# Output projection: the Winograd left operands of the first block pair stay in SBUF, with new homes for the output parts and gains, and residual rows that load after `W01`

A Trainium2 kernel in Tile, reviewed for correctness before it was run.

## The reference

~~~python
import jax, jax.numpy as jnp
from jax import lax
import numpy as np
D_MODEL = 2048
BATCH = 1
SEQ = 512
DEPTH = 2
CHUNK = 64
D_MIX = D_MODEL
D_GLA = D_MIX // 2
D_ATT = D_MIX - D_GLA
GLA_HEADS = 4
GLA_DK = D_GLA // 2 // GLA_HEADS
GLA_DV = D_GLA // GLA_HEADS
GLA_KW = GLA_HEADS * GLA_DK
GLA_GATE_RANK = 16
GLA_TAU = 16.0
ATT_HEADS = 8
ATT_HD = D_ATT // ATT_HEADS
LEFT_CHUNKS = 8
BAND = (LEFT_CHUNKS + 1) * CHUNK
REL_CLIP = 128
N_REL = 2 * REL_CLIP + 1
EPS = 1e-6
SPLIT_SIZES = (GLA_KW, GLA_KW, D_GLA, D_GLA, GLA_GATE_RANK, D_ATT, D_ATT, D_ATT, D_ATT)
D_IN = GLA_KW * 2 + D_GLA * 2 + GLA_GATE_RANK + D_ATT * 4
kernel_name = "hymba_gla_chunkattn_sandwich"
def rmsnorm(x, g):
    xf = x.astype(jnp.float32)
    y = xf * lax.rsqrt(jnp.mean(xf * xf, axis=-1, keepdims=True) + EPS) * g.astype(jnp.float32)
    return y.astype(x.dtype)
def split_columns(z):
    points = []
    acc = 0
    for s in SPLIT_SIZES[:-1]:
        acc += s
        points.append(acc)
    return jnp.split(z, points, axis=-1)
def gla_chunk_causal(q, k, v, log_a):
    out_dtype = v.dtype
    B, S, H, DK = q.shape
    DV = v.shape[-1]
    nc = S // CHUNK
    qf = q.astype(jnp.float32).reshape(B, nc, CHUNK, H, DK) * (DK ** -0.5)
    kf = k.astype(jnp.float32).reshape(B, nc, CHUNK, H, DK)
    vf = v.astype(jnp.float32).reshape(B, nc, CHUNK, H, DV)
    L = jnp.cumsum(log_a.astype(jnp.float32).reshape(B, nc, CHUNK, H, DK), axis=2)
    L_end = L[:, :, -1]
    k_dec = kf * jnp.exp(L_end[:, :, None] - L)
    U = jnp.einsum('bnchk,bnchv->bnhkv', k_dec, vf)
    A = jnp.exp(L_end)
    def step(state, inp):
        a, u = inp
        new = a[..., None] * state + u
        return new, new
    init = jnp.zeros((B, H, DK, DV), jnp.float32)
    _, states = lax.scan(step, init, (jnp.swapaxes(A, 0, 1), jnp.swapaxes(U, 0, 1)))
    states = jnp.swapaxes(states, 0, 1)
    o = jnp.einsum('bnchk,bnhkv->bnchv', qf, states)
    return o.reshape(B, S, H, DV).astype(out_dtype)
def chunk_band_attention(q, k, v, rel_bias):
    B, S, H, D = q.shape
    nc = S // CHUNK
    qc = q.reshape(B, nc, CHUNK, H, D)
    pad = ((0, 0), (LEFT_CHUNKS * CHUNK, 0), (0, 0), (0, 0))
    kp = jnp.pad(k, pad).reshape(B, nc + LEFT_CHUNKS, CHUNK, H, D)
    vp = jnp.pad(v, pad).reshape(B, nc + LEFT_CHUNKS, CHUNK, H, D)
    band_idx = jnp.arange(nc)[:, None] + jnp.arange(LEFT_CHUNKS + 1)[None, :]
    kb = kp[:, band_idx].reshape(B, nc, BAND, H, D)
    vb = vp[:, band_idx].reshape(B, nc, BAND, H, D)
    scores = jnp.einsum('bnqhd,bnkhd->bnhqk', qc, kb,
                        preferred_element_type=jnp.float32) * (D ** -0.5)
    qi = jnp.arange(CHUNK)[:, None] + LEFT_CHUNKS * CHUNK
    kj = jnp.arange(BAND)[None, :]
    rel = jnp.clip(qi - kj, -REL_CLIP, REL_CLIP) + REL_CLIP
    bias = rel_bias.astype(jnp.float32)[:, rel]
    key_chunk = band_idx - LEFT_CHUNKS
    valid = jnp.repeat(key_chunk >= 0, CHUNK, axis=1)
    scores = jnp.where(valid[None, :, None, None, :], scores + bias[None, None], -jnp.inf)
    p = jax.nn.softmax(scores, axis=-1).astype(v.dtype)
    o = jnp.einsum('bnhqk,bnkhd->bnqhd', p, vb)
    return o.reshape(B, S, H, D)
def hybrid_layer(x, w_in, w_out, g_pre, g_post, w_alpha, b_alpha, g_gla, g_att, rel_bias):
    B, S, _ = x.shape
    h = rmsnorm(x, g_pre)
    z = h @ w_in
    gq, gk, gv, gg, ga, aq, ak, av, ag = split_columns(z)
    log_a = jax.nn.log_sigmoid((ga @ w_alpha + b_alpha).astype(jnp.float32)) / GLA_TAU
    o_gla = gla_chunk_causal(gq.reshape(B, S, GLA_HEADS, GLA_DK),
                             gk.reshape(B, S, GLA_HEADS, GLA_DK),
                             gv.reshape(B, S, GLA_HEADS, GLA_DV),
                             log_a.reshape(B, S, GLA_HEADS, GLA_DK))
    o_gla = rmsnorm(o_gla, g_gla.reshape(GLA_HEADS, GLA_DV)).reshape(B, S, D_GLA)
    o_gla = o_gla * jax.nn.silu(gg)
    o_att = chunk_band_attention(aq.reshape(B, S, ATT_HEADS, ATT_HD),
                                 ak.reshape(B, S, ATT_HEADS, ATT_HD),
                                 av.reshape(B, S, ATT_HEADS, ATT_HD), rel_bias)
    o_att = rmsnorm(o_att, g_att.reshape(ATT_HEADS, ATT_HD)).reshape(B, S, D_ATT)
    o_att = o_att * jax.nn.silu(ag)
    y = jnp.concatenate([o_gla, o_att], axis=-1) @ w_out
    return x + rmsnorm(y, g_post)
def setup_inputs(seed: int = 0) -> dict:
    key = jax.random.key(seed)
    ks = jax.random.split(key, 10)
    x = jax.random.normal(ks[0], (BATCH, SEQ, D_MODEL), jnp.float32)
    w_in = jax.random.normal(ks[1], (DEPTH, D_MODEL, D_IN), jnp.float32) * (D_MODEL ** -0.5)
    w_out = jax.random.normal(ks[2], (DEPTH, D_MIX, D_MODEL), jnp.float32) * (D_MIX ** -0.5)
    g_pre = 1.0 + 0.02 * jax.random.normal(ks[3], (DEPTH, D_MODEL), jnp.float32)
    g_post = 1.0 + 0.02 * jax.random.normal(ks[4], (DEPTH, D_MODEL), jnp.float32)
    w_alpha = jax.random.normal(ks[5], (DEPTH, GLA_GATE_RANK, GLA_KW), jnp.float32) * (GLA_GATE_RANK ** -0.5)
    b_alpha = 0.1 * jax.random.normal(ks[6], (DEPTH, GLA_KW), jnp.float32)
    g_gla = 1.0 + 0.02 * jax.random.normal(ks[7], (DEPTH, D_GLA), jnp.float32)
    g_att = 1.0 + 0.02 * jax.random.normal(ks[8], (DEPTH, D_ATT), jnp.float32)
    rel_bias = 0.1 * jax.random.normal(ks[9], (DEPTH, ATT_HEADS, N_REL), jnp.float32)
    return {"x": x, "w_in": w_in, "w_out": w_out, "g_pre": g_pre, "g_post": g_post,
            "w_alpha": w_alpha, "b_alpha": b_alpha, "g_gla": g_gla, "g_att": g_att,
            "rel_bias": rel_bias}
def reference(x, w_in, w_out, g_pre, g_post, w_alpha, b_alpha, g_gla, g_att, rel_bias):
    h = x
    for l in range(DEPTH):
        h = hybrid_layer(h, w_in[l], w_out[l], g_pre[l], g_post[l], w_alpha[l], b_alpha[l],
                         g_gla[l], g_att[l], rel_bias[l])
    return h
_drawn_inputs = setup_inputs
def setup_inputs(seed=0):
    import zlib
    import numpy as np
    out = dict(_drawn_inputs(seed))
    spreads = {}
    factors = {}
    for name, (base, spread) in spreads.items():
        noise = np.random.default_rng([zlib.crc32(name.encode()), seed]).standard_normal(out[name].shape)
        drawn = base * np.exp(spread * noise) if base else spread * noise
        out[name] = __import__('jax').numpy.asarray(drawn.astype(out[name].dtype))
    for name, factor in factors.items():
        out[name] = (out[name] * factor).astype(out[name].dtype)
    return out
~~~

## The kernel before

This version passed the check below.

Parts that the change does not touch are left out, as marked.

~~~python
from contextlib import ExitStack, nullcontext
import concourse.bass as bass
import concourse.tile as tile
from concourse import mybir
from concourse._compat import with_exitstack
F32 = mybir.dt.float32
F32R = mybir.dt.float32r
BF16 = mybir.dt.bfloat16
AF = mybir.ActivationFunctionType
ALU = mybir.AluOpType
PSUM = bass.MemoryType.PSUM
DRAM = bass.MemoryType.DRAM
P = 128
L = 2
S = 512
D = 2048
W = 512
NT = S // P
KT = D // P
NCH = KT // 2
NB_IN = 14
NB = NB_IN + D // W
EPS = 1e-6
QS = 128 ** -0.5
NEG = -3.0e38
(AG0, AG1, GG0, GG1, GK, GQ, GV0, GV1, AV0, QK01, QK23, AV1, QK45, QK67) = range(NB_IN)
@with_exitstack
def hybrid_trunk(
    ctx: ExitStack,
    tc: tile.TileContext,
    x: bass.AP,
    xT: bass.AP,
# ... lines 33 to 40 left out
):
    nc = tc.nc
    cpool = ctx.enter_context(tc.tile_pool(name="cpool", bufs=1))
    slots = ctx.enter_context(tc.tile_pool(name="slots", bufs=1))
    ring = ctx.enter_context(tc.tile_pool(name="ring", bufs=4))
    tmp = ctx.enter_context(tc.tile_pool(name="tmp", bufs=8))
    small = ctx.enter_context(tc.tile_pool(name="small", bufs=6))
    ps_mm = ctx.enter_context(tc.tile_pool(name="ps_mm", bufs=4, space=PSUM))
    ps_ax = ctx.enter_context(tc.tile_pool(name="ps_ax", bufs=4, space=PSUM))
    dpool = ctx.enter_context(tc.tile_pool(name="dpool", bufs=1, space=DRAM))
# ... lines 51 to 53 left out
    serial = [0]
    def nm(s):
        serial[0] += 1
        return f"{s}_{serial[0]}"
    def slot(tag, shape, dtype=F32):
        return slots.tile([P] + shape, dtype, tag=tag, name=nm(tag))
    def rtile(tag, shape=(2, W), dtype=F32, bufs=4):
        return ring.tile([P] + list(shape), dtype, tag=tag, name=nm(tag), bufs=bufs)
    def t2(shape=(512,), dtype=F32):
        return tmp.tile([P] + list(shape), dtype, tag="t2", name=nm("t2"))
    def ev():
        return tmp.tile([P, 512], F32, tag="ev", name=nm("ev"), bufs=6)
    def sgt(shape):
        return tmp.tile([P] + shape, F32, tag="sg", name=nm("sg"), bufs=2)
    def sm(cols, tag="sm", bufs=None):
        return small.tile([P, cols], F32, tag=tag, name=nm(tag), **({"bufs": bufs} if bufs else {}))
    def aux():
        return ps_ax.tile([P, 512], F32, tag="ax", name=nm("ax"))
    def dram(shape, name):
        return dpool.tile(shape, F32, tag=name, name=name)
    x_mid = dram([S, D], "x_mid")
    sg_d = [dram([S, 1024], f"sg{l}") for l in range(L)]
    sa_d = [{(n, c): dram([P, 1024], f"{n}{l}{c}") for n in ("S1", "S2", "S3", "S4", "A22") for c in range(4)} for l in range(L)]
    so_d = [{(n, c): dram([P, 1024], f"o{n}{l}{c}") for n in ("S1", "S2", "S3", "S4") for c in range(4)} for l in range(L)]
    oa_d = [{(h, c): dram([P, 1024], f"oa{l}{h}{c}") for h in range(2) for c in range(4)} for l in range(L)]
    of_att = [[dram([P, 2, 512], f"fa{l}{c}") for c in range(4)] for l in range(L)]
    fac_d = [dram([P, 1024], f"fac{l}") for l in range(L)]
    def flat(t):
        return t.bitcast(F32).rearrange("p a b -> p (a b)")
    def split(hi, lo, src):
        nc.scalar.copy(hi, src)
        return nc.vector.tensor_tensor(out=lo, in0=src, in1=hi.bitcast(F32), op=ALU.subtract).ins
    def split_scaled(hi, lo, src, scale):
        nc.scalar.activation(hi, src, AF.Copy, scale=scale)
        nc.vector.scalar_tensor_tensor(
            out=lo, in0=src, scalar=scale, in1=hi.bitcast(F32), op0=ALU.mult, op1=ALU.subtract
        )
    gcol = cpool.tile([P, L * 2 * KT], F32, tag="gcol", name="gcol")
    cst = cpool.tile([P, 3 * P + 2], F32, tag="cst", name="cst")
# ... lines 93 to 95 left out
    mhalf = cpool.tile([P, 4], F32, tag="mhalf", name="mhalf")
    later = cpool.tile([P, P], F32R, tag="later", name="later")
    CO = (0, 4, 1, 5, 2, 6, 3, 7)
    OO = (5, 4, 7, 6, 2, 3, 0, 1)
    OL = (2, 3, 0, 1, 4, 5, 6, 7)
    PAIRS = ((AV0, AV1), (QK01, QK23), (QK45, QK67), (GK, GQ), (GV0, GV1), (GG0, GG1))
    W01, W23 = (NB_IN, NB_IN + 1), (NB_IN + 2, NB_IN + 3)
    OC = (2, 3, 0, 1)
    def order(text):
        return [("P" + z[0], int(z[1])) for z in text.split()]
    PROD = order("10 11 50 12 51 13 52 53 60 61 30 62 63 31 70 32 71 33 72 73 20 21 40 22 41 23 42 43")
    PROD_END = order("10 20 11 21 12 22 13 23 50 51 60 52 61 53 62 63 30 31 32 33 70 71 72 73 40 41 42 43")
    PROD_OUT = order("10 20 11 21 12 13 50 51 60 61 22 23 52 53 62 63 30 31 32 33 70 71 72 73 40 41 42 43")
    LEFT = {"P5": "S1", "P6": "S2", "P3": "S4", "P7": "S3", "P4": "A22"}
    last_cast = [None]
    class Job:
        def __init__(self, l, kind, c, b0, b1=None, pair=None):
            self.l, self.kind, self.c, self.b0, self.b1, self.pair = l, kind, c, b0, b1, pair
            self.a = None
        def fetch(self, tile_, blk, c):
            src = w[self.l, blk, c].rearrange("p (k n) -> p k n", k=2)
            if self is stream[0]:
                for kk in range(2):
                    nc.sync.dma_start(first_tokens(kk), xT[c].rearrange("p (k n) -> p k n", k=2)[:, kk, :])
# ... lines 120 to 123 left out
        def load(self):
            k, c, p, b0, b1 = self.kind, self.c, self.pair, self.b0, self.b1
            end = b0 >= NB_IN and k != "std"
            if end:
                c = OC[c]
            top, bottom = (c + 4, c) if end else (c, c + 4)
            if k == "std":
                self.raw = self.fetch(rtile("raw"), b0, c)
            elif k == "P1":
                p["H", self.c] = self.fetch(rtile("H"), b0, top)
            elif k == "P5":
                p["r", self.c] = self.fetch(rtile("raw"), b1, top)
            elif k == "P6":
                p["r", self.c] = self.fetch(rtile("raw"), b1, bottom)
            elif k == "P7":
                p["r", self.c] = self.fetch(rtile("raw"), b0, top)
            elif k == "P2" or (k == "P4" and end):
                p["r", self.c] = self.fetch(rtile("raw"), b0, bottom)
            sums = (so_d if end else sa_d)[self.l]
            src = sums.get((LEFT.get(k), c))
            if src is not None and not (k == "P5" and b0 == AV0):
                until(lambda: k == "P4" or (id(sums), LEFT[k], c) in written)
                self.a = rtile("sa", (2, 512), F32R)
                nc.sync.dma_start(flat(self.a), src)
        def high(self):
            k, c, p = self.kind, self.c, self.pair
            if k == "std":
                src = self.raw
            else:
                h, r = p["H", c], p.get(("r", c))
                src = h if k in ("P1", "P5", "P6", "P4") else r
                if k in ("P5", "P6") or (k == "P4" and self.b0 >= NB_IN):
                    nc.vector.tensor_tensor(out=h, in0=h, in1=r, op=ALU.add)
                elif k == "P7":
                    nc.vector.tensor_tensor(out=r, in0=h, in1=r, op=ALU.subtract)
            self.src = src
            self.wh = rtile("wh", dtype=F32R)
            for z in self.parts():
                last_cast[0] = nc.scalar.copy(self.wh[:, z, :], src[:, z, :]).ins
        def parts(self):
            return (slice(0, 1), slice(1, 2)) if self is stream[0] else (slice(0, 2),)
        def low(self):
            self.wl = rtile("wl", dtype=F32R, bufs=3)
            for z in self.parts():
                nc.vector.tensor_tensor(
                    out=self.wl[:, z, :], in0=self.src[:, z, :], in1=self.wh[:, z, :].bitcast(F32), op=ALU.subtract
                )
            if self.kind == "P2" and self.b0 < NB_IN:
                h = self.pair["H", self.c]
                nc.vector.tensor_tensor(out=h, in0=h, in1=self.src, op=ALU.add)
    stream = []
    for l in range(L):
# ... lines 176 to 179 left out
        else:
            stream += [Job(l, "std", c, b) for b in (AG0, AG1) for c in CO]
        for b0, b1 in PAIRS:
            pr = {}
            stream += [Job(l, k, c, b0, b1, pr) for k, c in PROD]
        for b0, b1 in (W01, W23) if l == L - 1 else (W01,):
            pr = {}
            stream += [Job(l, k, c, b0, b1, pr) for k, c in (PROD_OUT if b0 == NB_IN else PROD_END)]
        if l < L - 1:
            stream += [Job(l, "std", c, b) for half in range(2) for b in W23 for c in OL]
    done = {"load": 0, "high": 0, "low": 0}
    cursor = [0]
    def prepare(what, n):
        while done[what] < min(n, len(stream)):
            getattr(stream[done[what]], what)()
            done[what] += 1
    def take(l, blk, kind, c):
        i = cursor[0]
        job = stream[i]
        assert (job.l, job.b0, job.kind, job.c) == (l, blk, kind, c)
        for what in ("load", "high", "low"):
            prepare(what, i + 1)
        cursor[0] += 1
        return job
    def ahead():
        i = cursor[0]
        for what, n in (("load", 3), ("high", 3), ("low", 3), ("load", 4), ("high", 4), ("load", 5)):
            prepare(what, i + n)
    tasks = []
    delayed = []
    written = set()
    def pump(n):
        while n > 0 and (tasks or delayed):
            for entry in list(delayed):
                entry[0] -= 1
                if entry[0] <= 0:
                    delayed.remove(entry)
                    entry[1]()
            while tasks:
                try:
                    next(tasks[0])
                    break
                except StopIteration:
                    tasks.pop(0)
            n -= 1
    def until(cond):
        while not cond():
            assert tasks or delayed
            pump(1)
    def drain():
        while tasks or delayed:
            pump(1)
    class Pace:
        def __init__(self, rate, skip=0):
            self.rate, self.due, self.skip = rate, 0.0, skip
        def __call__(self):
            if self.skip > 0:
                self.skip -= 1
                return
            self.due += self.rate
            pump(int(self.due))
            self.due -= int(self.due)
    def std_gemm(l, blk, outs, chunks, operand, evac, rate=0.0, skip=0, lag=0):
        pss = {o: ps_mm.tile([P, W], F32, tag="mm", name=nm("mm")) for o in outs}
        pace = Pace(rate, skip)
        outs, n = list(outs), len(chunks)
        order = [(i, o) for i in range(n - lag) for o in outs]
        order += [(i, o) for o in outs for i in range(n - lag, n)]
        jobs = {}
        for i, o in order:
            c = chunks[i]
            if i not in jobs:
                jobs[i] = take(l, blk, "std", c)
            job = jobs[i]
            a = operand(o // 2, c)
            for kk in range(2):
                t = slice(kk * 256 + (o % 2) * P, kk * 256 + (o % 2 + 1) * P)
                ops = ((0, job.wh), (0, job.wl), (1, job.wh))
                for m, (part, rhs) in enumerate(ops):
                    nc.tensor.matmul(
                        pss[o], a(part, kk, o) if callable(a) else a[:, part, t], rhs[:, kk, :],
                        start=(i == 0 and kk == 0 and m == 0),
                        stop=(i == n - 1 and kk == 1 and m == 2),
                    )
            if o == outs[-1] and (i < n - lag or i == n - 1):
                ahead()
            if i == n - 1:
                evac(o, pss[o])
            pace()
    A = {}
    roles = ["XY", "YX"]
    def fast_gemm(l, pair, consume, rate=0.0, skip=0, feature_major=False, after=None, end=False, lag=0, ops=A):
        b0 = pair[0]
        acc = {n: [ps_mm.tile([P, W], F32, tag="mm", name=nm("mm")) for _ in range(2)] for n in roles[0]}
        roles.reverse()
        target = {"P1": "X", "P5": "Y", "P6": "X", "P3": "Y", "P7": "X", "P2": "Y", "P4": "X"}
        starts = ["P1", "P5", "P2"]
        if end:
            target.update(P2="Z", P4="Y")
            starts.append("P4")
        prod = (PROD_OUT if b0 == NB_IN else PROD_END) if end else PROD
        pace = Pace(rate, skip)
        keep = {}
        def copies(name, src):
            keep[name] = []
            for t in range(2):
                e = ev()
                nc.scalar.copy(e, src[t])
                keep[name].append(e)
        def combine(a, b, op, home):
            def f(dst=home):
                nc.vector.tensor_tensor(out=dst, in0=a, in1=b, op=op)
                return dst
            return f
        def finished(k, t):
            x_, y_ = acc["X"][t], acc["Y"][t]
            if k == "P3":
                consume(1, 0, t, None, combine(y_, keep["x"][t], ALU.subtract, keep["x"][t]))
            elif k == "P7":
                consume(1, 1, t, None, combine(keep["p5"][t], x_, ALU.subtract, keep["p5"][t]))
            elif k == "P2":
                consume(0, 0, t, None, combine(acc[target[k]][t], keep["p1"][t], ALU.add, keep["p1"][t]))
            elif k == "P4" and end:
                consume(0, 1, t, None, combine(y_, keep["x"][t], ALU.add, keep["x"][t]))
            elif k == "P4":
                consume(0, 1, t, x_, None)
        def matmuls(job, k, c, ts):
            a = job.a
            if a is None:
                key = {"P1": (0, 0, c), "P2": (1, 0, c), "P4": (1, 1, c), "P5": ("S1", c)}[k]
                until(lambda: key in ops)
                a = ops[key]
            out_ps = acc[target[k]]
            fresh = k in starts and c == 0
            for kk in range(2):
                if feature_major:
                    for ft in range(4):
                        f = slice(ft * P, (ft + 1) * P)
                        tok = slice(kk * 256, (kk + 1) * 256)
                        dst = out_ps[ft // 2][:, (ft % 2) * 256 : (ft % 2 + 1) * 256]
                        terms = ((job.wh, 0), (job.wh, 1), (job.wl, 0))
                        for m, (lhs, part) in enumerate(terms):
                            nc.tensor.matmul(
                                dst, lhs[:, kk, f], a[:, part, tok],
                                start=(fresh and kk == 0 and m == 0 and ft % 2 == 0),
                                stop=(c == 3 and kk == 1 and m == 2), skip_group_check=True,
                            )
                else:
                    for t in ts:
                        tok = slice(kk * 256 + t * P, kk * 256 + (t + 1) * P)
                        terms = ((0, job.wh), (0, job.wl), (1, job.wh))
                        for m, (part, rhs) in enumerate(terms):
                            nc.tensor.matmul(
                                out_ps[t], a[:, part, tok], rhs[:, kk, :],
                                start=(fresh and kk == 0 and m == 0),
                                stop=(c == 3 and kk == 1 and m == 2), skip_group_check=True,
                            )
        for k, c in prod:
            if k == "P2" and end and c == 0:
                acc["Z"] = [aux(), aux()]
            if lag and k == "P4" and c == 4 - lag:
                held = [take(l, b0, k, i) for i in range(c, 4)]
                for t in range(2):
                    for i in range(c, 4):
# ... lines 344 to 346 left out
                return
            job = take(l, b0, k, c)
            matmuls(job, k, c, range(2))
            ahead()
            if c == 3:
                if k == "P1":
                    copies("p1", acc["X"])
                elif k == "P5":
                    copies("p5", acc["Y"])
                elif k == "P6":
                    copies("x", acc["X"])
                else:
                    for t in range(2):
                        finished(k, t)
                    if k == "P7" and end:
                        copies("x", acc["X"])
            if after is not None:
                after(k, c)
            pace()
    def settled(src, comb):
        return src if comb is None else comb()
    def rsqrt(out_r, v):
        nc.gpsimd.tensor_tensor(out=out_r, in0=v, in1=mhalf[:, : v.shape[-1]], op=ALU.pow)
    def rms_scale(out_r, ms):
        v = sm(ms.shape[-1])
        nc.vector.tensor_scalar(out=v, in0=ms, scalar1=EPS, scalar2=None, op0=ALU.add)
        rsqrt(out_r, v)
    def square_sum(out_ss, pieces):
        n = len(pieces)
        ss = sm(5)
        nc.gpsimd.memset(ss[:, n : n + 1], EPS)
        for i, a in enumerate(pieces):
            j = t2((a.shape[-1],), BF16)
            nc.scalar.activation(j, a, AF.Square, scale=D ** -0.5, accum_out=ss[:, i : i + 1])
        nc.vector.tensor_reduce(out=out_ss, in_=ss[:, : n + 1], axis=mybir.AxisListType.X, op=ALU.add)
    A21 = ("g8", "g11", "g0", "g1")
    KEEP = ("g14", "g15", "g2", "g3")
    STAGE = ("g6", "g7", "g4", "g5", "g10")
    HOME = {("S1", c): tag for c, tag in enumerate(("g9", "g14", "g15", "g2"))}
    XS0 = (("g16", "g17"), ("g12", "g13"))
    XS1 = ("g9", "g10")
    def load_tokens(half, src, q):
        xs = []
        for j in range(2):
            t = 2 * half + j
# ... lines 392 to 395 left out
            else:
                row = [tmp.tile([P, 512], F32, tag=tag, name=nm(tag), bufs=2) for tag in ("bias", "bias", "sg", "sg")]
            o = 0
            for z in row:
                q.dma_start(z, src[t * P : (t + 1) * P, o : o + z.shape[-1]])
                o += z.shape[-1]
            xs.append(row)
        return xs
    def piece(row, c0, n):
        wd = row[0].shape[-1]
        return row[c0 // wd][:, c0 % wd : c0 % wd + n]
    full = {}
    def prep_half(l, half, xs):
        ss, r = sm(2), sm(2)
        for j in range(2):
            square_sum(ss[:, j : j + 1], xs[j])
            yield
        rsqrt(r, ss)
        for j in range(2):
            for z in xs[j]:
                nc.vector.tensor_scalar(out=z, in0=z, scalar1=r[:, j : j + 1], scalar2=None, op0=ALU.mult)
            yield
        base = l * 2 * KT
        h_end = next((i for i, z in enumerate(stream) if z.l == l - 1 and z.b0 == W01[0] and z.kind == "P4"), 0) + 1
        for ch in CO:
# ... lines 421 to 449 left out
            yield
    def make_sums(dst, tags, parts, home={}, chunks=range(4)):
        stage = [0]
        def put(name, c, src):
            if (name, c) in home:
                op = A[name, c] = slot(home[name, c], [2, 512], F32R)
# ... lines 456 to 484 left out
    VT = ("g16", "g17", "g4", "g5", "g6", "g7", "g12", "g13")
    V, U = {}, {}
# ... lines 487 to 494 left out
    def raw_tokens(ch):
        hi, i = rtile("sa", (2, 512), F32R), CO.index(ch) % 3
        if i == 2:
            lo = [tmp.tile([P, 512], F32R, tag="sg", name=nm("sg"), bufs=2) for _ in range(2)]
# ... lines 499 to 519 left out
    rb = tmp.tile([P, 512], F32, tag="bias", name=nm("bias"), bufs=2)
# ... lines 521 to 608 left out
    def layer(l):
# ... lines 610 to 720 left out
        AVT = {1: ("g0", "g1"), 0: ("g2", "g3")}
# ... lines 722 to 731 left out
        HEADS = (2, 3, 0, 1, 6, 7, 4, 5)
        def load_bias(n):
            if n >= 8:
                return
            b = tmp.tile([P, 512], F32, tag="bias", name=nm("bias"), bufs=2)
# ... lines 737 to 826 left out
        ORDER = (
# ... lines 828 to 853 left out
        QKT = {(0, 1): ("g4", "g5", "g6", "g7"), (0, 0): ("g8", "g9", "g10", "g11"),
# ... lines 855 to 875 left out
        fast_gemm(l, PAIRS[2], qk_consume(1), rate=2.1, feature_major=True)
        until(lambda: 0 in heads_done)
        tasks.insert(0, forget_gate_decay())
        kdh, kdl, gqT = [], [], []
        def transpose_q(t, z):
# ... lines 881 to 890 left out
        def kq_consume(j, h, t, src, comb):
            if j:
                if not gqT:
                    until(lambda: 6 in heads_done)
                    gqT.extend(slot(tag, [2, 512]) for tag in ("g12", "g13"))
                tasks.insert(0, transpose_q(2 * h + t, settled(src, comb)))
                return
            if not kdh:
                until(lambda: "done" in fgate)
                kdh.extend(slot(tag, [2, 512], F32R) for tag in ("g8", "g11"))
                kdl.extend(slot(tag, [2, 512], F32R) for tag in ("g14", "g15"))
            kd = settled(src, comb)
            z = kd if comb is not None else t2()
            nc.vector.tensor_tensor(out=z, in0=kd, in1=decay[h][:, t, :], op=ALU.mult)
            split(kdh[h][:, t, :], kdl[h][:, t, :], z)
        fast_gemm(l, PAIRS[3], kq_consume, rate=2.1)
        gla_done = set()
        og, O, normed = {}, {}, {}
        class Unit:
            def __init__(self, h, p, gvh, gvl, prev):
# ... lines 911 to 913 left out
            def outer(self):
# ... lines 915 to 918 left out
                for tt in range(2):
                    ops = []
                    for cc in range(2):
                        r = slice(cc * 64, (cc + 1) * 64)
                        kh, kl = kdh[p][r, tt, hk], kdl[p][r, tt, hk]
                        vh, vl = self.gvh[p][r, tt, hv], self.gvl[p][r, tt, hv]
                        ops.append(((kh, vh), (kh, vl), (kl, vh)))
                    for i in range(3):
                        for cc in range(2):
                            nc.tensor.matmul(
                                self.ps_u[cc][:, tt * 256 : (tt + 1) * 256], ops[cc][i][0], ops[cc][i][1],
                                start=(i == 0), stop=(i == 2),
                            )
            def states(self):
                h, p = self.h, self.p
                prev = self.prev
                for q in range(4):
                    n = 4 * p + q
                    cur = self.st[:, q, :]
                    u = self.ps_u[q % 2][:, (q // 2) * 256 : (q // 2 + 1) * 256]
                    if prev is None:
                        nc.vector.tensor_copy(cur, u)
                    else:
                        nc.vector.scalar_tensor_tensor(
                            out=cur, in0=prev, scalar=a_end[:, h * 8 + n : h * 8 + n + 1], in1=u,
                            op0=ALU.mult, op1=ALU.add,
                        )
                    prev = cur
            def read(self):
                h, p = self.h, self.p
                self.ps_o = aux()
                for tt in range(2):
                    for cc in range(2):
                        q = 2 * tt + cc
                        n = 4 * p + q
                        nc.tensor.matmul(
                            self.ps_o[cc * 64 : (cc + 1) * 64, tt * 256 : (tt + 1) * 256],
                            gqT[h // 2][:, h % 2, n * 64 : (n + 1) * 64], self.st[:, q, :],
                            start=True, stop=True,
                        )
            def norm(self):
                ss, self.r = sm(2), sm(2)
                for tt in range(2):
                    j = t2((256,), BF16)
                    nc.scalar.activation(
                        j, self.ps_o[:, tt * 256 : (tt + 1) * 256], AF.Square, scale=256 ** -0.5,
# ... lines 965 to 967 left out
            def evict(self):
                h, p = self.h, self.p
                if h >= 2:
                    if (2, p) not in normed:
                        z = slot(f"g{16 + p}", [2, 2, 256])
                        normed[2, p], normed[3, p] = z[:, :, 0, :], z[:, :, 1, :]
                else:
                    tag = ("bias", "sg")[h]
                    normed[h, p] = tmp.tile([P, 2, 256], F32, tag=tag, name=nm(tag), bufs=2)
                for tt in range(2):
                    nc.scalar.activation(
                        normed[h, p][:, tt, :], self.ps_o[:, tt * 256 : (tt + 1) * 256], AF.Copy,
                        scale=self.r[:, tt : tt + 1],
                    )
        OG = {(0, 2): "g14", (0, 3): "g15", (0, 0): "a120", (0, 1): "a121",
              (1, 2): "g4", (1, 3): "g5", (1, 0): "g6", (1, 1): "g7"}
        parts = {}
        def out_parts(c):
            if c not in parts:
                halves = [slot(tag, [2, 512]) for tag in (("g9", "g10"), ("g12", "g13"))[c % 2]]
                parts[c] = [halves[0][:, 0, :], halves[0][:, 1, :], halves[1][:, 0, :], halves[1][:, 1, :]]
                for half in range(2):
                    nc.sync.dma_start(
                        parts[c][2 * half].rearrange("p (k n) -> p k n", k=2),
                        of_att[l][c][:, :, half * 256 : (half + 1) * 256],
                    )
            return parts[c]
        def turn_gla(h, p):
            ps = aux()
            for f in range(2):
                for tt in range(2):
                    nc.tensor.transpose(
                        ps[:, f * 256 + tt * P : f * 256 + (tt + 1) * P],
                        normed[h, p][:, tt, f * P : (f + 1) * P], ident,
                    )
            assert p or h >= 2 or ("P2", h) in passed
            op = slot(OG[p, h], [2, 512], F32R)
            full_o = out_parts(h)[2 * p + 1]
            for f in range(2):
                kt = 2 * h + f
                nc.scalar.activation(
                    full_o[:, f * 256 : (f + 1) * 256], ps[:, f * 256 : (f + 1) * 256], AF.Copy,
                    scale=gcol[:, l * 2 * KT + KT + kt : l * 2 * KT + KT + kt + 1],
                )
            split(op[:, 0, :], op[:, 1, :], full_o)
            og[p, h] = op
            O[1, p, OC.index(h)] = op
        def gla_heads(j, gvh, gvl):
            units = []
            def new(k):
                h, p = 2 * j + k // 2, k % 2
                units.append(Unit(h, p, gvh, gvl, units[-1] if p else None))
                units[-1].outer()
            for _ in range(4):
                yield
            new(0)
            yield
            units[0].states()
            yield
            for k in range(4):
# ... lines 1028 to 1040 left out
                yield
            gla_done.update((2 * j, 2 * j + 1))
        gvh, gvl = {}, {}
        GV = {1: ("g4", "g5", "g6", "g7"), 0: ("g0", "g1", "g2", "g3")}
        passed = set()
        op_att = {}
        def fetch_operands(k, c):
            passed.add((k, c))
            for i in range(4):
                if ("P1", 3) in passed and 2 * i in heads_done and (0, i) not in op_att:
                    op_att[0, i] = O[0, 0, OC.index(i)] = slot(f"a11{i}", [2, 512], F32R)
                    nc.sync.dma_start(flat(op_att[0, i]), oa_d[l][0, i])
        def ready_parts(c):
            return parts[c] if (0, c) in og and (1, c) in og else None
        def gv_consume(j, h, t, src, comb):
            if (j, h) not in gvh:
                until(lambda: 4 in heads_done)
                gvh[j, h] = slot(GV[j][h], [2, 512], F32R)
                gvl[j, h] = slot(GV[j][2 + h], [2, 512], F32R)
            split(gvh[j, h][:, t, :], gvl[j, h][:, t, :], settled(src, comb))
            if h and t:
                tasks.append(gla_heads(j, [gvh[j, p] for p in range(2)], [gvl[j, p] for p in range(2)]))
        fast_gemm(l, PAIRS[4], gv_consume, rate=2)
        act_table("silu_and_others")
        def gg_consume(j, h, t, src, comb):
            until(lambda: len(gla_done) == 4)
            sg = t2()
            nc.scalar.activation(sg, settled(src, comb), AF.Silu)
            for i in range(2):
                dst = normed[2 * j + i, h][:, t, :]
                nc.vector.tensor_tensor(out=dst, in0=dst, in1=sg[:, i * 256 : (i + 1) * 256], op=ALU.mult)
                if t:
                    delayed.append([8 + 3 * i, lambda hd=2 * j + i: turn_gla(hd, h)])
        tasks.append(make_sums(so_d[l], ("g0", "g1", "g2", "g3"), ready_parts, chunks=OC))
        fast_gemm(l, PAIRS[5], gg_consume, rate=3, after=fetch_operands)
        A.clear()
        def operand_out(half, ch):
            if ch >= 4:
                return op_att[half, ch - 4]
            until(lambda: (half, ch) in og)
            return og[half, ch]
        ys = {}
        ssy = {}
        YS = (("a122", "a123", "g8", "g11"), ("g0", "g1", "g2", "g3"))
        def load_gain(n):
            gp = t2()
            src = g_post[l, n * W : (n + 1) * W]
            nc.sync.dma_start(gp, bass.AP(tensor=src.tensor, offset=src.offset, ap=[[0, P], [1, W]]))
            return gp
        def project(o, n, src, gp):
            if o not in ssy:
                ssy[o] = sm(5, "ssy", 4)
                nc.gpsimd.memset(ssy[o][:, 4:5], EPS)
            if (o, n // 2) not in ys:
                ys[o, n // 2] = slot(YS[n // 2][o], [1024])
            j = t2(dtype=BF16)
            nc.scalar.activation(j, src, AF.Square, scale=D ** -0.5, accum_out=ssy[o][:, n : n + 1])
            nc.vector.tensor_tensor(
                out=ys[o, n // 2][:, (n % 2) * W : (n % 2 + 1) * W], in0=src, in1=gp, op=ALU.mult
            )
        def out_evac(n):
            gp = load_gain(n)
            def f(o, ps):
                project(o, n, ps, gp)
            return f
        def finish_token(t, xs):
            s1, r = sm(1), sm(1)
            nc.vector.tensor_reduce(out=s1, in_=ssy[t], axis=mybir.AxisListType.X, op=ALU.add)
            rsqrt(r, s1)
            yield
            end = last and t == NT - 1
            step = 512 if end else xs[0].shape[-1]
            for i in range(D // step):
                h, o = i * step // 1024, i * step % 1024
                xt, yt = piece(xs, i * step, step), ys[t, h][:, o : o + step]
                if end and i == 3:
                    nc.scalar.activation(yt, yt, AF.Copy, scale=r)
                    nc.gpsimd.tensor_tensor(out=xt, in0=yt, in1=xt, op=ALU.add)
                else:
                    nc.vector.scalar_tensor_tensor(out=xt, in0=yt, scalar=r, in1=xt, op0=ALU.mult, op1=ALU.add)
                q = (nc.sync, nc.scalar)[i % 2] if last and t > 1 else nc.gpsimd
                q.dma_start((out if last else x_mid)[t * P : (t + 1) * P, i * step : (i + 1) * step], xt)
                yield
        def finish(pair, xs):
            for j in range(2):
                yield from finish_token(2 * pair + j, xs[j])
            if not last:
                yield from prep_half(l + 1, pair, xs)
                if pair == 0:
                    yield from load_forget_gate(l + 1)
        x_src = x if l == 0 else x_mid
        xs = []
        def residual_rows():
            for half in range(2):
                xs.append(load_tokens(half, x_src, nc.gpsimd))
                yield
        tasks.append(residual_rows())
        def out_consume(n):
            gains = [load_gain(n + j) for j in range(2)]
            def f(j, h, t, src, comb):
                o = 2 * h + t
                project(o, n + j, comb(t2()), gains[j])
                if last and n == 2:
                    if (j, h, t) == (1, 0, 1):
                        tasks.append(finish(0, xs[0]))
                    if (j, h) == (0, 1):
                        for _ in finish_token(o, xs[1][t]):
                            pass
            return f
        fast_gemm(l, W01, out_consume(0), rate=3, end=True, ops=O)
        drain()
        if last:
            fast_gemm(l, W23, out_consume(2), rate=3, end=True, lag=3, ops=O)
        else:
            for half in range(2):
                for b in W23:
                    std_gemm(l, b, (2 * half, 2 * half + 1), OL, operand_out, out_evac(b - NB_IN), rate=3, lag=2)
                    if half == 0 and b == W23[0]:
                        for i in range(4):
                            op_att[1, i] = rtile("sa", (2, 512), F32R)
                            nc.sync.dma_start(flat(op_att[1, i]), oa_d[l][1, i])
                if half == 1:
                    drain()
                tasks.append(finish(half, xs[half]))
    for l in range(L):
        layer(l)
    drain()
_OUTS = [((S, D), "float32")]
def kernel(**inputs):
# ... lines 1170 to 1178 left out
    for st in starts:
        n = W // len(st)
        blocks.append(np.concatenate([w_in[:, :, s : s + n] for s in st], axis=2))
    blocks += [w_out[:, :, i * W : (i + 1) * W] for i in range(D // W)]
    wb = np.stack(blocks, axis=1)
# ... lines 1184 to 1204 left out
    for name, a in arrays_in.items():
        a = np.ascontiguousarray(a)
        arrays[f"in_{name}_dram"] = a
        args.append(nc.dram_tensor(f"in_{name}_dram", a.shape, mybir.dt.from_np(a.dtype), kind="ExternalInput").ap())
    for i, (shape, dtype) in enumerate(_OUTS):
        args.append(nc.dram_tensor(f"out_{i}_dram", shape, mybir.dt.from_np(np.dtype(dtype)), kind="ExternalOutput").ap())
    with tile.TileContext(nc, schedule_with_timeline_sim=True) as tc:
        hybrid_trunk(tc, *args)
    r = _run(nc, [arrays], core_ids=[0])
    return r.results[0]["out_0_dram"].reshape(1, S, D)
~~~

## The change

The fast output product over `W01` used to write its operand sums S1 to S4 to DRAM and read them back. The new `output_sums` task builds them in place from the four quadrant parts as each GLA head is turned. It keeps them in `g0`..`g3` and the `sa` ring, reusing a slot once the product that read it has been issued. Only the last layer still stores them, in one shared `so_d`, for its second product `W23`. The parts of chunks 0 and 1 get their own storage, the first two gains move to the `bias` tag, and the residual rows load after `W01`.

~~~diff
--- before.py
+++ after.py
@@ -73,9 +73,9 @@
         return dpool.tile(shape, F32, tag=name, name=name)
     x_mid = dram([S, D], "x_mid")
     sg_d = [dram([S, 1024], f"sg{l}") for l in range(L)]
     sa_d = [{(n, c): dram([P, 1024], f"{n}{l}{c}") for n in ("S1", "S2", "S3", "S4", "A22") for c in range(4)} for l in range(L)]
-    so_d = [{(n, c): dram([P, 1024], f"o{n}{l}{c}") for n in ("S1", "S2", "S3", "S4") for c in range(4)} for l in range(L)]
+    so_d = {(n, c): dram([P, 1024], f"o{n}{c}") for n in ("S1", "S2", "S3", "S4") for c in range(4)}
     oa_d = [{(h, c): dram([P, 1024], f"oa{l}{h}{c}") for h in range(2) for c in range(4)} for l in range(L)]
     of_att = [[dram([P, 2, 512], f"fa{l}{c}") for c in range(4)] for l in range(L)]
     fac_d = [dram([P, 1024], f"fac{l}") for l in range(L)]
     def flat(t):
@@ -138,11 +138,11 @@
             elif k == "P7":
                 p["r", self.c] = self.fetch(rtile("raw"), b0, top)
             elif k == "P2" or (k == "P4" and end):
                 p["r", self.c] = self.fetch(rtile("raw"), b0, bottom)
-            sums = (so_d if end else sa_d)[self.l]
+            sums = so_d if end else sa_d[self.l]
             src = sums.get((LEFT.get(k), c))
-            if src is not None and not (k == "P5" and b0 == AV0):
+            if src is not None and b0 != NB_IN and not (k == "P5" and b0 == AV0):
                 until(lambda: k == "P4" or (id(sums), LEFT[k], c) in written)
                 self.a = rtile("sa", (2, 512), F32R)
                 nc.sync.dma_start(flat(self.a), src)
         def high(self):
@@ -305,9 +305,9 @@
                 consume(0, 1, t, x_, None)
         def matmuls(job, k, c, ts):
             a = job.a
             if a is None:
-                key = {"P1": (0, 0, c), "P2": (1, 0, c), "P4": (1, 1, c), "P5": ("S1", c)}[k]
+                key = {"P1": (0, 0, c), "P2": (1, 0, c), "P4": (1, 1, c)}.get(k) or (LEFT[k], c)
                 until(lambda: key in ops)
                 a = ops[key]
             out_ps = acc[target[k]]
             fresh = k in starts and c == 0
@@ -980,19 +980,55 @@
                         scale=self.r[:, tt : tt + 1],
                     )
         OG = {(0, 2): "g14", (0, 3): "g15", (0, 0): "a120", (0, 1): "a121",
               (1, 2): "g4", (1, 3): "g5", (1, 0): "g6", (1, 1): "g7"}
-        parts = {}
+        parts, gains = {}, []
+        PARTS = {2: ("g9", "g10"), 3: ("g12", "g13"), 0: ("g16", "g17")}
         def out_parts(c):
             if c not in parts:
-                halves = [slot(tag, [2, 512]) for tag in (("g9", "g10"), ("g12", "g13"))[c % 2]]
-                parts[c] = [halves[0][:, 0, :], halves[0][:, 1, :], halves[1][:, 0, :], halves[1][:, 1, :]]
+                if c in PARTS:
+                    halves = [slot(tag, [2, 512]) for tag in PARTS[c]]
+                    parts[c] = [z[:, i, :] for z in halves for i in range(2)]
+                else:
+                    parts[c] = [t2() for _ in range(4)]
                 for half in range(2):
                     nc.sync.dma_start(
                         parts[c][2 * half].rearrange("p (k n) -> p k n", k=2),
                         of_att[l][c][:, :, half * 256 : (half + 1) * 256],
                     )
             return parts[c]
+        used = set()
+        def output_sums():
+            def put(name, i, src, tag=None):
+                op = O[name, i] = slot(tag, [2, 512], F32R) if tag else rtile("sa", (2, 512), F32R)
+                with tc.issue_after(last_cast[0]):
+                    split(op[:, 0, :], op[:, 1, :], src)
+                if last:
+                    nc.gpsimd.dma_start(so_d[name, OC[i]], flat(op))
+                    written.add((id(so_d), name, OC[i]))
+            def sub(dst, a, b):
+                nc.vector.tensor_tensor(out=dst, in0=a, in1=b, op=ALU.subtract)
+            for i0 in (0, 2):
+                for name in ("S1", "S2"):
+                    for i in (i0, i0 + 1):
+                        while (1, OC[i]) not in og:
+                            yield
+                        a11, _, a21, a22 = parts[OC[i]]
+                        sub(a22, *((a21, a22) if name == "S1" else (a22, a11)))
+                        put(name, i, a22, None if i0 else f"g{i + 2 * (name == 'S2')}")
+                        yield
+            for name in ("S4", "S3"):
+                for i in range(4):
+                    while (("P5", "P6")[i // 2], i % 2 + 2 * (name == "S3")) not in used or (0, OC[i]) not in og:
+                        yield
+                    a11, a12, a21, a22 = parts[OC[i]]
+                    if name == "S4":
+                        sub(a12, a12, a22)
+                        put(name, i, a12, f"g{i}")
+                    else:
+                        sub(a11, a11, a21)
+                        put(name, i, a11)
+                    yield
         def turn_gla(h, p):
             ps = aux()
             for f in range(2):
                 for tt in range(2):
@@ -1011,8 +1047,12 @@
                 )
             split(op[:, 0, :], op[:, 1, :], full_o)
             og[p, h] = op
             O[1, p, OC.index(h)] = op
+            if len(og) == 8:
+                for n in range(2):
+                    gains.append(tmp.tile([P, W], F32, tag="bias", name=nm("bias"), bufs=2))
+                    load_gain(n, gains[n])
         def gla_heads(j, gvh, gvl):
             units = []
             def new(k):
                 h, p = 2 * j + k // 2, k % 2
@@ -1049,10 +1089,8 @@
             for i in range(4):
                 if ("P1", 3) in passed and 2 * i in heads_done and (0, i) not in op_att:
                     op_att[0, i] = O[0, 0, OC.index(i)] = slot(f"a11{i}", [2, 512], F32R)
                     nc.sync.dma_start(flat(op_att[0, i]), oa_d[l][0, i])
-        def ready_parts(c):
-            return parts[c] if (0, c) in og and (1, c) in og else None
         def gv_consume(j, h, t, src, comb):
             if (j, h) not in gvh:
                 until(lambda: 4 in heads_done)
                 gvh[j, h] = slot(GV[j][h], [2, 512], F32R)
@@ -1062,17 +1100,20 @@
                 tasks.append(gla_heads(j, [gvh[j, p] for p in range(2)], [gvl[j, p] for p in range(2)]))
         fast_gemm(l, PAIRS[4], gv_consume, rate=2)
         act_table("silu_and_others")
         def gg_consume(j, h, t, src, comb):
-            until(lambda: len(gla_done) == 4)
+            if t == 0:
+                until(lambda: len(gla_done) == 4 and (j or {(1, 2), (1, 3)} <= set(og)))
+                for i in range(2):
+                    out_parts(2 * j + i)
             sg = t2()
             nc.scalar.activation(sg, settled(src, comb), AF.Silu)
             for i in range(2):
                 dst = normed[2 * j + i, h][:, t, :]
                 nc.vector.tensor_tensor(out=dst, in0=dst, in1=sg[:, i * 256 : (i + 1) * 256], op=ALU.mult)
                 if t:
                     delayed.append([8 + 3 * i, lambda hd=2 * j + i: turn_gla(hd, h)])
-        tasks.append(make_sums(so_d[l], ("g0", "g1", "g2", "g3"), ready_parts, chunks=OC))
+        tasks.append(output_sums())
         fast_gemm(l, PAIRS[5], gg_consume, rate=3, after=fetch_operands)
         A.clear()
         def operand_out(half, ch):
             if ch >= 4:
@@ -1081,10 +1122,9 @@
             return og[half, ch]
         ys = {}
         ssy = {}
         YS = (("a122", "a123", "g8", "g11"), ("g0", "g1", "g2", "g3"))
-        def load_gain(n):
-            gp = t2()
+        def load_gain(n, gp):
             src = g_post[l, n * W : (n + 1) * W]
             nc.sync.dma_start(gp, bass.AP(tensor=src.tensor, offset=src.offset, ap=[[0, P], [1, W]]))
             return gp
         def project(o, n, src, gp):
@@ -1098,9 +1138,9 @@
             nc.vector.tensor_tensor(
                 out=ys[o, n // 2][:, (n % 2) * W : (n % 2 + 1) * W], in0=src, in1=gp, op=ALU.mult
             )
         def out_evac(n):
-            gp = load_gain(n)
+            gp = load_gain(n, t2())
             def f(o, ps):
                 project(o, n, ps, gp)
             return f
         def finish_token(t, xs):
@@ -1129,16 +1169,13 @@
                 if pair == 0:
                     yield from load_forget_gate(l + 1)
         x_src = x if l == 0 else x_mid
         xs = []
-        def residual_rows():
-            for half in range(2):
-                xs.append(load_tokens(half, x_src, nc.gpsimd))
-                yield
-        tasks.append(residual_rows())
         def out_consume(n):
-            gains = [load_gain(n + j) for j in range(2)]
+            if n:
+                gains[:] = [load_gain(n + j, t2()) for j in range(2)]
             def f(j, h, t, src, comb):
+                until(lambda: len(gains) == 2)
                 o = 2 * h + t
                 project(o, n + j, comb(t2()), gains[j])
                 if last and n == 2:
                     if (j, h, t) == (1, 0, 1):
@@ -1146,10 +1183,11 @@
                     if (j, h) == (0, 1):
                         for _ in finish_token(o, xs[1][t]):
                             pass
             return f
-        fast_gemm(l, W01, out_consume(0), rate=3, end=True, ops=O)
+        fast_gemm(l, W01, out_consume(0), rate=3, after=lambda k, c: used.add((k, c)), end=True, ops=O)
         drain()
+        xs.extend(load_tokens(half, x_src, nc.gpsimd) for half in range(2))
         if last:
             fast_gemm(l, W23, out_consume(2), rate=3, end=True, lag=3, ops=O)
         else:
             for half in range(2):
~~~

## The check

The check is the build for the chip, then a run in the instruction-level simulator with its race detector on. The run must end, and the outputs must be finite and agree with the reference within bounds. The ways it can end:

A. it passes
B. a data race: two accesses to the same memory (SBUF, PSUM or DRAM) that nothing orders, a PSUM bank conflict among them
C. a semaphore race: a wait that different increments can meet, or an increment or clear that is not ordered with a wait and can change what the wait sees
D. deadlock or hang: instructions wait on each other for ever, whether the build finds the cycle, the simulator stops, or the run times out
E. NaN or inf turns up in an output or on the way
F. wrong values: finite, but they differ from the reference by more than the check allows
G. a read of memory that was never written or still holds another tile's data, or an access out of bounds
H. the build refuses the kernel: no space, an operand or instruction that the hardware rules do not allow, or a check of the builder such as low-precision accumulation
I. the chip stops the program with an error

## The review, before the run

**Slots and order**

- `g0`..`g3`: these held `gvh`/`gvl` of j=0, and every reader is traced before `len(gla_done) == 4`. They then hold S1[0], S1[1], S2[0], S2[1]. S4[i] takes `g{i}` after `used` contains P5 0, P5 1, P6 0, P6 1, which are exactly the products that read those tiles. Safe.
- `sa` ring, four buffers: the order is S1[2], S1[3], S2[2], S2[3], then S3[0..3]. S3 waits for P5 2, P5 3, P6 2, P6 3, the matching readers. `b0 != NB_IN` stops the `W01` loads from taking ring slots. The last A22 loads of the GG product are traced earlier. Safe.
- `g16`/`g17`: `parts[0]` replaces `normed[2..3, p]`. The wait for `{(1, 2), (1, 3)} <= set(og)` puts the allocation after the last `turn_gla` that reads them. Safe.
- `parts[1]`: four of the eight `t2` buffers are held, two of them until S4[3] and two until S3[3]. The rest serve `sg`, `comb(t2())` and `j`. The work that S3[3] needs can run with those, so there is no cycle.
- `bias`: gains are loaded at `len(og) == 8`, after both `normed[0, p]` tiles are read. `load_gain` is defined by then, because the last delays of 8 and 11 outlast the 3 pumps left in GG.
- `load_tokens` now follows `drain()`, so `g9`, `g10`, `g12`, `g13`, `g16`, `g17` and `bias` have no later reader of their old tiles.
- `issue_after(last_cast[0])`: the latest cast belongs to job cursor+3. Besides its source from `fetch` and `high`, it needs only the `wh` slot of job cursor−1, whose matmuls are already traced. No cycle.

**Trace-time waits**

In `PROD_OUT`, 50, 51, 60 and 61 need only i=0,1. 52 needs og (1, 0), which arrives through `delayed`. 30 needs S4[0], whose condition P5 0 is long met. The `assert tasks or delayed` in `until` holds. The `W23` loads use keys `OC[i]`, matching `c = OC[c]`.

**Arithmetic of the sums (least trusted)**

From `high`, the right operands are:
- T1 = B11+B12 (P5)
- T2 = T1+B22 (P6)
- B22 for P3, the same `r` tile that P6 added
- T3 = T2−B11 (P7)
- T4 = T2+B21 (P4)

From `finished`:
- C11 = P1+P2
- C12 = (P5+P3)−(P1+P6)
- C22 = P5−(P1+P6+P7)
- C21 = P1+P6+P7+P4

P3 is not in `starts`, so it adds onto P5 in PSUM.

`sub(a22, ...)` gives S1 = A21−A22 and then S2 = S1−A11. `sub(a11, a11, a21)` gives S3 = A11−A21. C11, C21 and C22 come out right with these. C12 becomes A11·B12 + (S4−S2)·B22, so S4 must be A12+S2.

The code does `sub(a12, a12, a22)` while `a22` holds S2, so S4 = A12−S2. That is the textbook Winograd sign, but this sign variant does not use it.

In numbers, take A = (1, 2; 3, 4) and B = (5, 6; 7, 8).
- S1=−1, S2=−2, S3=−2.
- P1=5, P5=−11, P6=−38, P7=−28, P4=104.
- C21=43 and C22=50 are right.
- C12 = 22+P3, and the true value is 22, so S4 must be 0. The code makes it 4, so P3=32 and C12=54.

Signs folded into stored weights cannot rescue this. C11 and C22 pin all four blocks, and the B22 coefficient of C12 is A12−2·S2 in any case.

So columns 512..1023 of y for tokens 0..255 carry an extra −2·S2·B22, which is as large as the signal. It also enters `ssy` and thus the row's norm. Both layers do this in `W01`, and the last layer repeats it in `W23` from `so_d`, spoiling columns 1536..2047. Everything stays finite and ordered.

Shapes, the F32 views through `flat`, and SBUF sizes (all 1024 floats per `g` tag) are unchanged.

Chances: A 5%, B 1%, C 0.5%, D 5%, E 0.5%, F 84%, G 1%, H 3%, I 0%.

Forecast: F

## The result

The version gave wrong values.

~~~text
output 0 (1, 512, 2048): relative error 6.285e-01 (under 2e-2 is asked for); farthest at (0, 112, 766): 7.121140480041504 for -3.281160831451416
~~~

## The repair

A later version passed the same check. Against the failing version:

~~~diff
--- before.py
+++ after.py
@@ -1016,19 +1016,19 @@
                         sub(a22, *((a21, a22) if name == "S1" else (a22, a11)))
                         put(name, i, a22, None if i0 else f"g{i + 2 * (name == 'S2')}")
                         yield
             for name in ("S4", "S3"):
                 for i in range(4):
                     while (("P5", "P6")[i // 2], i % 2 + 2 * (name == "S3")) not in used or (0, OC[i]) not in og:
                         yield
                     a11, a12, a21, a22 = parts[OC[i]]
                     if name == "S4":
-                        sub(a12, a12, a22)
+                        nc.vector.tensor_tensor(out=a12, in0=a12, in1=a22, op=ALU.add)
                         put(name, i, a12, f"g{i}")
                     else:
                         sub(a11, a11, a21)
                         put(name, i, a11)
                     yield
         def turn_gla(h, p):
             ps = aux()
             for f in range(2):
                 for tt in range(2):
~~~

## Why

**The fault.** `output_sums` builds the left operand sums S1 to S4 of a seven-product (Winograd-type) 2×2 block product. Two of its lines disagree about signs:

- `sub(a22, *((a21, a22) if name == "S1" else (a22, a11)))`
- `sub(a12, a12, a22)`

The first is applied twice in place: S1 = A21−A22, then S2 = S1−A11. Both passes finish for all four `i` before the loop `for name in ("S4", "S3")` starts, so `a22` holds S2 by then. The second line therefore makes S4 = A12−S2.

**What the product needs.** The printed `high` and `finished` fix it.

- P5 multiplies S1 by T1 = B11+B12 into Y.
- P6 multiplies S2 by T2 = T1+B22 into X, on top of P1 = A11·B11.
- P3 multiplies S4 by the tile that P6 fetched, B22, into Y on top of P5.
- At P3, `combine(y_, keep["x"][t], ALU.subtract, ...)` gives C12 = (P5+P3)−(P1+P6).

Expanding, P5−P1−P6 = A11·B12 − S2·B22. For C12 = A11·B12 + A12·B22, S4 must be A12+S2. With A12−S2, the result carries an extra −2·S2·B22.

In numbers, A = (1, 2; 3, 4) and B = (5, 6; 7, 8) give C12 = 54 instead of 22. The other three blocks come out right.

**How the message comes about.** P3 calls `consume(1, 0, t, ...)`. In `out_consume`, `o = 2 * h + t` is then 0 or 1 (tokens 0..255) and the block is `n + j`. For `W01` that is block 1, columns 512..1023. The reported farthest element, token 112 and column 766, lies inside that region.

The bad block also enters `ssy`, so the norm of each of those rows is wrong. Layer 0 runs only `W01` this way and passes its error on to layer 1. Layer 1 repeats the fault in `W01`, and again in `W23`, which reads the same S4 back from `so_d`. Every value stays finite and nothing is unordered, so the first sign is the comparison: 6.285e-01 against 2e-2.

**The repair.** It has one changed line: the subtraction becomes `nc.vector.tensor_tensor(out=a12, in0=a12, in1=a22, op=ALU.add)`. S4 is then A12+S2 (0 in the example), P3 supplies the missing A12·B22 + S2·B22, and C12 is right up to rounding. This cures the cause. It changes no order, slot or bound.

Nothing else differs between the failing and the passing version. So the shared `so_d`, the new homes of the parts, the gains on tag `bias`, the reuse of the `sa` ring, `issue_after` and the later `load_tokens` were not the cause. The lines for S1, S2 and S3 stay as they were.

**Not settled.** No run splits 6.285e-01 between the two layers, or between `W01` and `W23`. Most of the old `make_sums` body is left out, so the sign it used for S4 cannot be read here.

## On a chip

A chip would spoil the same blocks in the same way, and a wrong sign raises no error: it is the operation of a VectorE instruction that runs exactly as written. This rests on the kernel's code; no run on a chip is shown.

## The review in hindsight

The review named the fault and the letter. The deciding step was to derive the left operand from the consumer instead of judging the new sums by their familiar form: it read the right operands from `high` and the recombination from `finished`, then concluded "C12 becomes A11·B12 + (S4−S2)·B22, so S4 must be A12+S2". The small numeric example confirmed it by showing C21 and C22 right and C12 wrong. It also placed the damage at columns 512..1023 of tokens 0..255, where the farthest error (token 112, column 766) was found.

One loose spot is the size, "as large as the signal". The extra term is twice a sum of three parts times B22, so for unrelated parts of like size it would exceed the true block rather than match it. The forecast did not depend on this.

## What to carry to other kernels

When a change rewrites how the operand sums of a Strassen- or Winograd-type product are formed, derive each sum from the products and the recombination that consume it; a textbook sign need not hold once the signs of the others differ from the textbook. Put a 2×2 block of small numbers through every product and compare all four results, since one wrong sum can leave three blocks exact. For sums updated in place, write down what the tile holds at each later read: here, at S4, `a22` held S2, not A22.
